# A change to a kernel

A Trainium2 kernel in Tile. Each change is traced through the code before it is run; then its result is given, and at the end why.

## The inputs

From the reference program:

~~~python
D_MODEL = 1024
BATCH = 1
SEQ = 1024
DEPTH = 1
N_ATT_HEADS = 4
ATT_DK = 64
ATT_DV = 2 * ATT_DK
ATT_QK_W = N_ATT_HEADS * 2 * ATT_DK
ATT_V_W = N_ATT_HEADS * ATT_DV
Q_BLOCK = 128
CHUNK = 128
SGU_GROUPS = 4
SGU_GROUP_DIM = 128
SGU_W = SGU_GROUPS * SGU_GROUP_DIM
IN_W = 2 * ATT_QK_W + ATT_V_W + 2 * SGU_W
BRANCH_W = ATT_V_W + SGU_W
N_EXPERTS = 16
CAP_FACTOR = 2
D_FF_EXPERT = 2048
EPS = 1e-6
kernel_name = "hybrid_diffattn_sgu_ec_moe_encoder"
_drawn_inputs = setup_inputs
def setup_inputs(seed: int = 0) -> dict:
    key = jax.random.key(seed)
    ks = jax.random.split(key, 24)
    f32 = jnp.float32
    L, D = DEPTH, D_MODEL
    nrm = lambda k, shape, scale: jax.random.normal(k, shape, f32) * scale
    return {
        "x": jax.random.normal(ks[0], (BATCH, SEQ, D), f32),
        "norm_mix_g": 1.0 + nrm(ks[1], (L, D), 0.02),
        "w_in": nrm(ks[2], (L, D, IN_W), D ** -0.5),
        "w_gate": nrm(ks[3], (L, D, 2 * D), D ** -0.5),
        "b_gate": nrm(ks[4], (L, 2 * D), 0.02),
        "lam_q1": nrm(ks[5], (L, ATT_DK), 0.1),
        "lam_k1": nrm(ks[6], (L, ATT_DK), 0.1),
        "lam_q2": nrm(ks[7], (L, ATT_DK), 0.1),
        "lam_k2": nrm(ks[8], (L, ATT_DK), 0.1),
        "subln_g": 1.0 + nrm(ks[9], (L, ATT_DV), 0.02),
        "sgu_ln_g": 1.0 + nrm(ks[10], (L, SGU_W), 0.02),
        "sgu_ln_b": nrm(ks[11], (L, SGU_W), 0.02),
        "sgu_w": nrm(ks[12], (L, SGU_GROUPS, CHUNK, CHUNK), CHUNK ** -0.5),
        "sgu_b": 1.0 + nrm(ks[13], (L, SGU_GROUPS, CHUNK), 0.02),
        "w_branch": nrm(ks[14], (L, BRANCH_W, D), (BRANCH_W // 2) ** -0.5),
        "w_out": nrm(ks[15], (L, D, D), D ** -0.5),
        "norm_ffn_g": 1.0 + nrm(ks[16], (L, D), 0.02),
        "w_router": nrm(ks[17], (L, D, N_EXPERTS), D ** -0.5),
        "w_e_gate": nrm(ks[18], (L, N_EXPERTS, D, D_FF_EXPERT), D ** -0.5),
        "w_e_up": nrm(ks[19], (L, N_EXPERTS, D, D_FF_EXPERT), D ** -0.5),
        "w_e_down": nrm(ks[20], (L, N_EXPERTS, D_FF_EXPERT, D), D_FF_EXPERT ** -0.5),
        "final_norm_g": 1.0 + nrm(ks[21], (D,), 0.02),
    }
def setup_inputs(seed=0):
    import zlib
    import numpy as np
    out = dict(_drawn_inputs(seed))
    spreads = {}
    factors = {'b_gate': 8.0,
     'lam_q1': 8.0,
     'lam_k2': 3.091,
     'subln_g': 5.011,
     'sgu_ln_g': 6.726,
     'sgu_ln_b': 7.367,
     'sgu_b': 7.644,
     'norm_ffn_g': 4.49,
     'final_norm_g': 2.749}
    for name, (base, spread) in spreads.items():
        noise = np.random.default_rng([zlib.crc32(name.encode()), seed]).standard_normal(out[name].shape)
        drawn = base * np.exp(spread * noise) if base else spread * noise
        out[name] = __import__('jax').numpy.asarray(drawn.astype(out[name].dtype))
    for name, factor in factors.items():
        out[name] = (out[name] * factor).astype(out[name].dtype)
    return out
~~~

## The kernel

This version passes the check below. Lines that stand in the diff are not repeated here, as marked.

~~~python
import math
from contextlib import ExitStack
import concourse.bass as bass
import concourse.tile as tile
from concourse import mybir
from concourse._compat import with_exitstack
F32 = mybir.dt.float32
F32R = mybir.dt.float32r
BF = mybir.dt.bfloat16
I32 = mybir.dt.int32
AF = mybir.ActivationFunctionType
OP = mybir.AluOpType
AX = mybir.AxisListType
S, D = 1024, 1024
H = 4
# ... lines 16 to 22 stand in the diff
    return ap.bitcast(F32)
@with_exitstack
def block_kernel(ctx, tc, x, wpre, wexp, cols, rows, sguw, out):
    nc = tc.nc
    ctx.enter_context(tc.manual_schedule())
# ... lines 28 to 37 stand in the diff
        return psp.tile(list(shape), F32, name=name, tag="t", bufs=2)
    mm = nc.tensor.matmul
    raw, hi, lo = {}, {}, {}
# ... lines 41 to 52 stand in the diff
        nc.vector.tensor_sub(l, r, f32(h))
        hi[i], lo[i] = h, l
    def advance(i, sa, ra):
        while state["load"] <= min(i + ra, NPIECE - 1):
            load(state["load"])
            state["load"] += 1
        while state["split"] <= min(i + sa, NPIECE - 1):
            split(state["split"])
            state["split"] += 1
    def take(i):
        return hi.pop(i), lo.pop(i)
    colt = cst.tile([128, 33 + 128], F32, name="colt")
    nc.gpsimd.dma_start(colt, cols)
    g_mix, b_gate, g_sub, g_ffn = colt[:, 0:8], colt[:, 8:24], colt[:, 24:25], colt[:, 25:33]
    w_r = colt[:, 33:161].rearrange("p (k e) -> p k e", k=8)
    ramp = cst.tile([128, 128], F32, name="ramp")
    nc.gpsimd.iota(ramp, pattern=[[1, 128]], base=0, channel_multiplier=-1,
                   allow_small_or_imprecise_dtypes=True)
    ident = cst.tile([128, 128], F32, name="ident")
    nc.vector.tensor_scalar(ident, ramp, 0.0, None, op0=OP.is_equal)
    tri = cst.tile([128, 128], BF, name="tri")
    nc.vector.tensor_scalar(tri, ramp, 0.0, None, op0=OP.is_ge)
    ones_b = cst.tile([128, 128], BF, name="ones_b")
    nc.vector.memset(ones_b, 1.0)
    ones_f = cst.tile([128, 128], F32, name="ones_f")
    nc.vector.memset(ones_f, 1.0)
    slots_f = cst.tile([128, 128], F32, name="slots_f")
    nc.gpsimd.iota(slots_f, pattern=[[1, 128]], base=1, channel_multiplier=0,
                   allow_small_or_imprecise_dtypes=True)
    stat = cst.tile([128, 8, 8], F32, name="stat")
    acc_d = drm.tile([S, D], F32, name="acc_d")
    h2_d = drm.tile([S, D], F32, name="h2_d")
    gate_d = drm.tile([16, 128, 1024], F32, name="gate_d")
    stk_d = drm.tile([10, 128, 1024], F32R, name="stk_d")
    def bcast_row(t, lo_, n):
        nc.gpsimd.dma_start(t, bass.AP(tensor=rows.tensor, offset=rows.offset + lo_, ap=[[0, 128], [1, n]]))
    def rstd_of(dst, ssq, n, eng=None):
        nc.vector.tensor_scalar(dst, ssq, 1.0 / n, EPS, op0=OP.mult, op1=OP.add)
        nc.vector.reciprocal(dst, dst)
        nc.scalar.activation(dst, dst, AF.Sqrt)
    xt = []
    for t in range(8):
        v = slot([128, 1024], F32, "x")
        nc.sync.dma_start(v, x[t * 128:(t + 1) * 128, :])
# ... lines 97 to 116 stand in the diff
                nc.tensor.transpose(p[:, j * 128:(j + 1) * 128], xt[4 * n + j][:, k * 128:(k + 1) * 128], ident)
            h_, l_ = hT[k][0][:, n * 512:(n + 1) * 512], hT[k][1][:, n * 512:(n + 1) * 512]
            nc.scalar.activation(h_, p, AF.Copy, scale=g_mix[:, k:k + 1])
            nc.vector.scalar_tensor_tensor(l_, p, g_mix[:, k:k + 1], f32(h_), op0=OP.mult, op1=OP.subtract)
    def gemm_t(p, w, rh, halves=(0, 1), cut=lambda w, k: w[:, k * 128:(k + 1) * 128], nk=8):
        wh, wl = w
        for ns in (halves if isinstance(halves[0], tuple) else (halves,)):
            for k in range(nk):
                rhh, rhl = rh[k]
                for a, b, first, last in ((wh, rhh, k == 0, False), (wh, rhl, False, False),
                                          (wl, rhh, False, k == nk - 1)):
                    for n in ns:
                        mm(p[:, n * 512:(n + 1) * 512], cut(a, k), b[:, n * 512:(n + 1) * 512],
                           start=first, stop=last)
    def gemm_n(p, lhs, ws):
        for k in range(8):
            lh, ll = lhs(k)
            wh, wl = ws[k // 2]
            wh, wl = wh[:, (k % 2) * 512:(k % 2 + 1) * 512], wl[:, (k % 2) * 512:(k % 2 + 1) * 512]
# ... lines 136 to 155 stand in the diff
        p = pbig("psn")
        v = slot([128, 2, 512], F32, "sn")
        for j in range(2):
            t = 2 * tp + j
            gemm_n(p[:, j * 512:(j + 1) * 512], col_tok(t), ws)
            nc.scalar.activation(v[:, j], p[:, j * 512:(j + 1) * 512], AF.Gelu, accum_out=stat[:, 2, t:t + 1])
            nc.vector.tensor_scalar(stat[:, 3, t:t + 1], stat[:, 2, t:t + 1], -1.0 / 512, None, op0=OP.mult)
            nc.vector.tensor_scalar(v[:, j], v[:, j], stat[:, 3, t:t + 1], None, op0=OP.add)
            jk = slot([128, 512], F32, "junk")
            nc.scalar.activation(jk, v[:, j], AF.Square, accum_out=stat[:, 4, t:t + 1])
        sn.append(v)
    ws = None
    rstd_of(stat[:, 5, :], stat[:, 4, :], 512)
    for t in range(8):
        v = sn[t // 2][:, t % 2]
        nc.vector.scalar_tensor_tensor(v, v, stat[:, 5, t:t + 1], lng[:, 0], op0=OP.mult, op1=OP.mult)
        nc.vector.tensor_add(v, v, lng[:, 1])
    lam = cst.tile([128, 4], F32, name="lam")
    lj = cst.tile([128, 64], F32, name="lj")
    for j in range(2):
        o = 512 + 128 * j
        nc.vector.scalar_tensor_tensor(lj, sgub[:, o:o + 64], 1.0, sgub[:, o + 64:o + 128], op0=OP.mult,
                                       op1=OP.mult, accum_out=lam[:, j:j + 1])
    def gate_block(b):
        advance(PG + b, SA, RA)
        p = pbig("pg")
        gemm_t(p, take(PG + b), hT)
        g = slot([128, 1024], F32, "gst")
        nc.scalar.activation(g, p, AF.Sigmoid, bias=b_gate[:, b:b + 1])
        nc.gpsimd.dma_start(gate_d[b], g)
    for b in range(2):
        gate_block(b)
    bT = uT
    for g in range(4):
        p = pbig("pz")
        for c in range(8):
            mm(p[:, c * 128:(c + 1) * 128], sn[c // 2][:, c % 2, g * 128:(g + 1) * 128], swt[:, g, :],
               start=True, stop=True)
        z = slot([128, 8, 128], F32, "z")
        nc.vector.tensor_tensor(z, p.rearrange("p (c t) -> p c t", c=8),
                                sgub[:, None, g * 128:(g + 1) * 128].to_broadcast([128, 8, 128]), op=OP.add)
        nc.vector.tensor_mul(uT[g], uT[g], z.rearrange("p c t -> p (c t)"))
    for b in range(2, 16):
        gate_block(b)
# ... lines 200 to 206 stand in the diff
        p = pbig("pv")
        for j in range(2):
            gemm_n(p[:, j * 512:(j + 1) * 512], col_tok(2 * tp + j), ws)
        vh, vl = slot([128, 2, 512], F32R, "vh"), slot([128, 2, 512], F32R, "vl")
        pr = p.rearrange("p (a c) -> p a c", a=2)
        nc.scalar.activation(vh, pr, AF.Copy)
        nc.vector.tensor_sub(vl, pr, f32(vh))
        vv.append((vh, vl))
    ws = None
    stk = {}
    for h in range(H):
        Q = [slot([128, 1024], F32R, f"Q{c}") for c in range(2)]
        K = [slot([128, 1024], F32R, f"K{c}") for c in range(2)]
        LQ = slot([128, 1024], F32R, "LQ")
        LK = slot([128, 1024], F32R, "LK")
        for j, (dst, lw, sc) in enumerate(((Q, LQ, 0.125), (K, LK, 1.0))):
            advance(PQK + 2 * h + j, SA, RA)
            p = pbig("pqk")
            gemm_t(p, take(PQK + 2 * h + j), hT)
            for c in range(2):
                r, o = slice(64 * c, 64 * c + 64), slice(64 - 64 * c, 128 - 64 * c)
                nc.scalar.activation(dst[c][r], p[r], AF.Copy, scale=sc)
                nc.vector.scalar_tensor_tensor(lw[r], p[r], sc, f32(dst[c][r]), op0=OP.mult, op1=OP.subtract)
                nc.gpsimd.dma_start(dst[c][o], dst[c][r] if j == 0 else lw[r])
        st = [Q[0], Q[1], K[0], K[1], LQ]
        if h >= 2:
            for j in range(5):
                nc.gpsimd.dma_start(stk_d[(h - 2) * 5 + j], st[j])
# ... lines 235 to 255 stand in the diff
            r = slice(64 * c, 64 * c + 64)
            qs = slice(qt * 128, qt * 128 + 128)
            for n in range(2):
# ... lines 259 to 321 stand in the diff
        nc.scalar.activation(bh, bT[g], AF.Copy)
        nc.vector.tensor_sub(bl, bT[g], f32(bh))
        bhl.append((bh, bl))
    bT = uT = None
# ... lines 326 to 342 stand in the diff
    def gate_in(b):
        g = slot([128, 1024], F32, "gin")
        nc.sync.dma_start(g, gate_d[b])
        return g
    mx = []
    for dt in range(8):
        if dt % 2 == 0:
            advance(PBS + dt // 2, SA, RA)
            w = take(PBS + dt // 2)
        m = gate_in(8 + dt)
        p = pbig("pys")
        gemm_t(p, w, bhl, nk=4, cut=lambda w, k, o=(dt % 2) * 512: w[:, o + k * 128:o + (k + 1) * 128])
        nc.vector.tensor_mul(m, m, p)
        mx.append(m)
        if dt % 2 == 0:
            subln(dt // 2)
    oT = bhl = None
    mT = []
    for dt in range(8):
        if dt % 2 == 0:
            advance(PBA + dt // 2, SA, RA)
            w = take(PBA + dt // 2)
        ga = gate_in(dt)
        p = pbig("pya")
        gemm_t(p, w, ahl, nk=4, cut=lambda w, k, o=(dt % 2) * 512: w[:, o + k * 128:o + (k + 1) * 128])
        nc.vector.tensor_mul(ga, ga, p)
        nc.vector.tensor_add(ga, ga, mx[dt])
        mx[dt] = None
        mh, ml = slot([128, 1024], F32R, "mh"), slot([128, 1024], F32R, "ml")
        nc.scalar.activation(mh, ga, AF.Copy)
        nc.vector.tensor_sub(ml, ga, f32(mh))
        mT.append((mh, ml))
    ahl = None
    gfb = slot([128, 1024], F32, "gfb")
    bcast_row(gfb, 1792, 1024)
    wr = cst.tile([128, 8, 16], F32, name="wr")
    nc.vector.tensor_tensor(wr, w_r, g_ffn[:, :, None].to_broadcast([128, 8, 16]), op=OP.mult)
    advance(PO, 7, 8)
    wo = [take(PO + k) for k in range(8)]
    aff = cst.tile([128, 8, 16], F32, name="aff")
    topv = None
    theta = cst.tile([16, 1], F32, name="theta")
    def sorted_list(src):
        dst = sml.tile([16, 128], F32, name="srt", bufs=2)
        cur = src
        for r in range(16):
            nc.vector.max(dst[:, 8 * r:8 * r + 8], cur)
            if r < 15:
                nx = sml.tile([16, 128], F32, name="srw", bufs=2)
                nc.vector.match_replace(nx, dst[:, 8 * r:8 * r + 8], cur, -3.0e38)
                cur = nx
        return dst
    def bitonic(m):
        d = 64
        while d:
            nx = sml.tile([16, 128], F32, name="bit", bufs=3)
            a = m.rearrange("p (b two d) -> p b two d", two=2, d=d)
            b = nx.rearrange("p (b two d) -> p b two d", two=2, d=d)
            nc.vector.tensor_tensor(b[:, :, 0], a[:, :, 0], a[:, :, 1], op=OP.max)
            nc.vector.tensor_tensor(b[:, :, 1], a[:, :, 0], a[:, :, 1], op=OP.min)
# ... lines 403 to 409 stand in the diff
        ts = slice(t * 128, t * 128 + 128)
        for k in range(8):
            (mh, ml), (wh, wl) = mT[k], wo[k]
            for a, b, f, l in ((mh, wh, k == 0, False), (mh, wl, False, False), (ml, wh, False, k == 7)):
                for n in range(2):
# ... lines 415 to 432 stand in the diff
        nc.vector.tensor_reduce(rs[:, 2:3], pl, axis=AX.X, op=OP.max)
        nc.vector.scalar_tensor_tensor(rs[:, 3:4], rs[:, 2:3], -1.0, rs[:, 1:2], op0=OP.mult, op1=OP.mult)
# ... lines 435 to 440 stand in the diff
        row = sml.tile([16, 128], F32, name="row", bufs=2)
        nc.vector.tensor_scalar(row, pt, sg, None, op0=OP.mult)
        srt = sorted_list(row)
        if t == 0:
            topv = srt
        else:
            m = sml.tile([16, 128], F32, name="bit", bufs=3)
            nc.vector.scalar_tensor_tensor(m, srt, -1.0, topv, op0=OP.mult, op1=OP.max)
            if t < 7:
# ... lines 450 to 455 stand in the diff
    thb = cst.tile([128, 16], F32, name="thb")
    nc.vector.tensor_copy(thb, pth)
    thbb = thb[:, None, :].to_broadcast([128, 8, 16])
    gt = cst.tile([128, 8, 16], BF, name="gt")
    eq = cst.tile([128, 8, 16], BF, name="eq")
    nc.vector.tensor_tensor(eq, aff, thbb, op=OP.is_equal)
    nc.vector.tensor_tensor(gt, aff, thbb, op=OP.is_gt)
    def prefix(p, m, last):
        mm(p, tri, m, start=True, stop=False)
        for t in range(1, 8):
            mm(p[:, t:, :], ones_b, m[:, t - 1:t, :].to_broadcast([128, 8 - t, 16]), start=False,
               stop=last and t == 7)
    pc = psml("pc", (128, 8, 16))
    prefix(pc, eq, False)
    for t in range(8):
        mm(pc, ones_b, gt[:, t:t + 1, :].to_broadcast([128, 8, 16]), start=False, stop=(t == 7))
    sel = cst.tile([128, 8, 16], BF, name="sel")
    nc.vector.scalar_tensor_tensor(sel, pc, float(CAP), eq, op0=OP.is_le, op1=OP.mult)
    nc.vector.tensor_add(sel, sel, gt)
    pc2 = psml("pc2", (128, 8, 16))
    prefix(pc2, sel, True)
    slotm = cst.tile([128, 8, 16], F32, name="slotm")
    nc.vector.tensor_tensor(slotm, pc2, sel, op=OP.mult)
    aux = cst.tile([128, 8, 16, 5], BF, name="aux")
    tmp = cst.tile([128, 8, 16], F32, name="auxt")
    nc.gpsimd.iota(aux[:, :, :, 0], pattern=[[1, 8], [0, 16]], base=0, channel_multiplier=0,
                   allow_small_or_imprecise_dtypes=True)
    nc.gpsimd.iota(aux[:, :, :, 1], pattern=[[0, 8], [0, 16]], base=0, channel_multiplier=1,
                   allow_small_or_imprecise_dtypes=True)
    nc.vector.tensor_copy(aux[:, :, :, 2], aff)
    nc.vector.tensor_tensor(tmp, aff, aux[:, :, :, 2], op=OP.subtract)
    nc.vector.tensor_copy(aux[:, :, :, 3], tmp)
    nc.vector.tensor_tensor(aux[:, :, :, 4], tmp, aux[:, :, :, 3], op=OP.subtract)
    IDX, GV, XS, XT, HT, GU = {}, {}, {}, {}, {}, {}
    def prep(e):
        oh = slot([128, 8, 128], BF, "oh")
        nc.vector.tensor_tensor(oh, slots_f[:, None, :].to_broadcast([128, 8, 128]),
                                slotm[:, :, e:e + 1].to_broadcast([128, 8, 128]), op=OP.is_equal)
        pa = psml("pa", (128, 8))
        for t in range(8):
            mm(pa[:, 0:5], oh[:, t, :], aux[:, t, e, :], start=(t == 0), stop=(t == 7))
        ax = sml.tile([128, 8], F32, name="ax", bufs=3)
        nc.vector.tensor_copy(ax[:, 0:5], pa[:, 0:5])
        idx = sml.tile([128, 1], I32, name="idx", bufs=3)
        nc.vector.scalar_tensor_tensor(idx, ax[:, 0:1], 128.0, ax[:, 1:2], op0=OP.mult, op1=OP.add)
        nc.vector.tensor_add(ax[:, 5:6], ax[:, 2:3], ax[:, 3:4])
        nc.vector.tensor_add(ax[:, 6:7], ax[:, 5:6], ax[:, 4:5])
        xs = slot([128, 1024], F32, "xs")
        nc.gpsimd.indirect_dma_start(out=xs, out_offset=None, in_=h2_d[:, :],
                                     in_offset=bass.IndirectOffsetOnAxis(ap=idx[:, :1], axis=0))
        IDX[e], GV[e], XS[e] = idx, ax[:, 6:7], xs
    def xst(e):
        xh, xl = slot([128, 8, 128], F32R, "xh"), slot([128, 8, 128], F32R, "xl")
        for j in range(2):
            pt = psml("pxs", (128, 4, 128))
            for k in range(4):
                nc.tensor.transpose(pt[:, k, :], XS[e][:, (4 * j + k) * 128:(4 * j + k + 1) * 128], ident)
            js = slice(4 * j, 4 * j + 4)
            nc.scalar.activation(xh[:, js], pt, AF.Copy)
            nc.vector.tensor_sub(xl[:, js], pt, f32(xh[:, js]))
# ... lines 516 to 526 stand in the diff
                for n in range(2):
                    mm(p[:, n * 512:(n + 1) * 512], a[:, k, :], b[:, n * 512:(n + 1) * 512], start=f, stop=l)
        hh = slot([128, 2, 512], F32, "hh")
        nc.scalar.activation(hh[:, 0], p[:, 0:512], AF.Silu)
# ... lines 531 to 544 stand in the diff
        base = NPRE + (e * 4 + q) * 12 + 8
        for f in range(4):
            advance(base + f, MSA, MRA)
            wh, wl = take(base + f)
            st, en = q == 0 and f == 0, q == 3 and f == 3
            for a, b, s_, l in ((0, wh, st, False), (0, wl, False, False), (1, wh, False, en)):
                for n in range(2):
                    mm(p[:, n * 512:(n + 1) * 512], ht[:, a, f, :], b[:, n * 512:(n + 1) * 512],
                       start=s_, stop=l)
        if q == 3:
            y = slot([128, 1024], F32, "y")
            nc.scalar.activation(y, p, AF.Copy, scale=GV[e])
            nc.gpsimd.indirect_dma_start(out=acc_d[:, :], out_offset=bass.IndirectOffsetOnAxis(
                ap=IDX[e][:, :1], axis=0), in_=y, in_offset=None, compute_op=OP.add)
            Y.pop(e)
    prep(0)
    xst(0)
# ... lines 562 to 575 stand in the diff
    for t in range(8):
        ts = slice(t * 128, t * 128 + 128)
        v = slot([128, 1024], F32, "fx")
        nc.sync.dma_start(v, acc_d[ts, :])
        j = slot([128, 1024], F32, "fj")
        rs = sml.tile([128, 8], F32, name="rs", bufs=3)
        nc.scalar.activation(j, v, AF.Square, accum_out=rs[:, 0:1])
# ... lines 583 to 588 stand in the diff
    w_in, w_gate, w_br, w_out = a["w_in"][0], a["w_gate"][0], a["w_branch"][0], a["w_out"][0]
    def cols(w):
        return [b.reshape(8, 128, 128).transpose(1, 0, 2).reshape(128, 1024)
                for b in np.split(w, w.shape[1] // 128, axis=1)]
    def wide(w):
        return [w[256 * j:256 * j + 256].reshape(2, 128, 512).transpose(1, 0, 2).reshape(128, 1024)
                for j in range(4)]
    def branch(w):
        v = w.reshape(4, 128, 4, 2, 128).transpose(2, 1, 3, 0, 4)
        return [v[j].reshape(128, 1024) for j in range(4)]
    q, k, v, u, s = (w_in[:, 512 * j:512 * j + 512] for j in range(5))
    qk = [m for pair in zip(cols(q), cols(k)) for m in pair]
    pre = cols(u) + wide(s) + cols(w_gate) + wide(v) + qk + branch(w_br[512:]) + branch(w_br[:512]) \
        + [w_out[128 * j:128 * j + 128] for j in range(8)]
    wpre = np.stack(pre)
    ex = np.empty((E, 4, 12, 128, 1024), w_out.dtype)
    gate, up, down = a["w_e_gate"][0], a["w_e_up"][0], a["w_e_down"][0]
    ex[:, :, :8, :, :512] = gate.reshape(E, 8, 128, 4, 512).transpose(0, 3, 1, 2, 4)
    ex[:, :, :8, :, 512:] = up.reshape(E, 8, 128, 4, 512).transpose(0, 3, 1, 2, 4)
    ex[:, :, 8:] = down.reshape(E, 4, 4, 128, 1024)
    colv = np.concatenate([a["norm_mix_g"][0].reshape(8, 128).T, a["b_gate"][0].reshape(16, 128).T,
                           a["subln_g"][0].reshape(1, 128).T, a["norm_ffn_g"][0].reshape(8, 128).T,
                           a["w_router"][0].reshape(8, 128, 16).transpose(1, 0, 2).reshape(128, 128)], axis=1)
    rowv = np.concatenate([a["sgu_ln_g"][0], a["sgu_ln_b"][0], a["sgu_b"][0].reshape(-1),
                           a["lam_q1"][0], a["lam_k1"][0], a["lam_q2"][0], a["lam_k2"][0],
                           a["norm_ffn_g"][0], a["final_norm_g"]])
    sguw = a["sgu_w"][0].transpose(2, 0, 1)
    return [("x", a["x"][0]), ("wpre", wpre), ("wexp", ex.reshape(E * 48, 128, 1024)), ("cols", colv),
            ("rows", rowv), ("sguw", sguw)]
def kernel(**inputs):
    import numpy as _np
    import concourse.bacc as _bacc
    from concourse.bass_utils import run_bass_kernel_spmd as _run
    nc = _bacc.Bacc("TRN2", target_bir_lowering=False, num_devices=1)
    arrays, args = {}, []
    for name, a in _pack(inputs):
        a = _np.ascontiguousarray(a)
        arrays[name] = a
        args.append(nc.dram_tensor(name, a.shape, mybir.dt.from_np(a.dtype), kind="ExternalInput").ap())
    args.append(nc.dram_tensor("out_0", (S, D), F32, kind="ExternalOutput").ap())
    with tile.TileContext(nc) as tc:
        block_kernel(tc, *args)
    r = _run(nc, [arrays], core_ids=[0])
    return r.results[0]["out_0"].reshape(1, S, D)
~~~

## The check

Each version is built for the chip and then run in the instruction-level simulator with its race detector on. The run must end, and the outputs must be finite and agree with the reference within bounds. A version can fail by a data race, a semaphore race, a deadlock, NaN or inf, wrong values, a read of memory that it has not written, or a refusal by the build. The simulator fills memory that was never written with NaN and refuses most reads of bytes that still belong to an earlier tile. Tile gives a tile its slot at its first write; tiles of one tag take their slots in the order in which the code first writes them, while other ready work may be reordered; a deadlock over slots is found when the kernel is built. The race detector takes semaphore waits and drains, with what follows from them, as order. Queue order serves between TensorE's matmuls and transposes, except in the row-tile case below; on another engine it does not order a compute instruction's write after an earlier compute instruction's read, whatever the distance. It also counts as data races, when nothing orders them, two engines on one PSUM bank and 32-partition quadrant, reads included; two matmuls from different row tiles of one tiling mode into one bank and quadrant; and two Pool instructions in which different Q7 cores both read or both write the same 16 partitions, the cores being counted from each operand's start partition. A wait on an engine's compute instruction covers its earlier compute instructions. Most reads of SBUF or PSUM bytes last written under another tensor's name are refused, padding included.

## Change 1, to the kernel above

~~~diff
--- before.py
+++ after.py
@@ -16,7 +16,8 @@
 E, CAP = 16, 128
 EPS = 1e-6
 LAMBDA_INIT = 0.2
-NSLOT = 46
+NSLOT = 37
+NEXTRA = 10
 PU, PS_, PG, PV, PQK, PBS, PBA, PO = 0, 4, 8, 24, 28, 36, 40, 44
 NPRE = 52
 def f32(ap):
@@ -28,10 +29,14 @@
     cst = ctx.enter_context(tc.tile_pool(name="cst", bufs=1))
     big = ctx.enter_context(tc.tile_pool(name="big", bufs=1))
     sml = ctx.enter_context(tc.tile_pool(name="sml", bufs=2))
+    ext = ExitStack()
+    extra = {"pool": ext.enter_context(tc.tile_pool(name="ext0", bufs=1))}
     psp = ctx.enter_context(tc.tile_pool(name="psp", bufs=1, space=bass.MemoryType.PSUM))
     drm = ctx.enter_context(tc.tile_pool(name="drm", bufs=1, space=bass.MemoryType.DRAM))
     def slot(shape, dt, name):
         return big.tile(shape, dt, name=name, tag="s", bufs=NSLOT)
+    def slot2(shape, dt, name):
+        return extra["pool"].tile(shape, dt, name=name, tag="s2", bufs=NEXTRA)
     def pbig(name, shape=(128, 1024)):
         return psp.tile(list(shape), F32, name=name, tag="P", bufs=3)
     def psml(name, shape=(128, 512)):
@@ -41,12 +46,12 @@
     state = {"load": 0, "split": 0}
     NPIECE = NPRE + E * 48
     def load(i):
-        t = slot([128, 1024], F32, "raw")
+        t = (slot2 if i >= NPRE and i % 2 else slot)([128, 1024], F32, "raw")
         src = wpre[i] if i < NPRE else wexp[i - NPRE]
         nc.sync.dma_start(t, src)
         raw[i] = t
     def split(i):
-        h = slot([128, 1024], F32R, "whi")
+        h = (slot2 if PO <= i < NPRE else slot)([128, 1024], F32R, "whi")
         l = slot([128, 1024], F32R, "wlo")
         r = raw.pop(i)
         nc.scalar.activation(h, r, AF.Copy)
@@ -97,20 +102,17 @@
         xt.append(v)
         if t == 3:
             load(0)
-            state["load"] = 1
-    lng = slot([128, 2, 512], F32, "lng")
-    bcast_row(lng, 0, 1024)
-    sgub = slot([128, 768], F32, "sgub")
-    bcast_row(sgub, 1024, 768)
-    swt = slot([128, 4, 128], F32, "swt")
-    nc.gpsimd.dma_start(swt, sguw)
-    hT = [(slot([128, 1024], F32R, "hTh"), slot([128, 1024], F32R, "hTl")) for _ in range(8)]
-    def prep_half(n):
+            load(1)
+            state["load"] = 2
+    hT = [((slot2 if k < 5 else slot)([128, 1024], F32R, "hTh"), (slot2 if k < 5 else slot)([128, 1024], F32R, "hTl"))
+          for k in range(8)]
+    def norm_x(n):
         for t in range(4 * n, 4 * n + 4):
             j = slot([128, 1024], F32, "junk")
             nc.scalar.activation(j, xt[t], AF.Square, accum_out=stat[:, 0, t:t + 1])
             rstd_of(stat[:, 1, t:t + 1], stat[:, 0, t:t + 1], D)
             nc.vector.tensor_scalar(xt[t], xt[t], stat[:, 1, t:t + 1], None, op0=OP.mult)
+    def turn_x(n):
         for k in range(8):
             p = psml("pT") if k % 2 else pbig("pTb", (128, 512))
             for j in range(4):
@@ -136,20 +138,38 @@
             mm(p, lh, wh, start=(k == 0), stop=False)
             mm(p, lh, wl, start=False, stop=False)
             mm(p, ll, wh, start=False, stop=(k == 7))
-    SA, RA = 1, 3
-    prep_half(0)
-    prep_half(1)
+    SA, RA = 2, 5
+    norm_x(0)
+    turn_x(0)
+    advance(PU, 1, 1)
+    w0, w1 = take(PU), take(PU + 1)
+    pu0, pu1 = pbig("pu"), pbig("pu")
+    gemm_t(pu0, w0, hT, halves=(0,))
+    norm_x(1)
+    gemm_t(pu1, w1, hT, halves=(0,))
+    turn_x(1)
+    lng = slot([128, 2, 512], F32, "lng")
+    bcast_row(lng, 0, 1024)
+    sgub = slot([128, 768], F32, "sgub")
+    bcast_row(sgub, 1024, 768)
+    swt = slot([128, 4, 128], F32, "swt")
+    nc.gpsimd.dma_start(swt, sguw)
     uT = []
     for b in range(4):
-        advance(PU + b, SA, RA)
-        p = pbig("pu")
-        gemm_t(p, take(PU + b), hT, halves=((0,), (1,)) if b < 1 else (0, 1))
+        if b < 2:
+            p = (pu0, pu1)[b]
+            gemm_t(p, (w0, w1)[b], hT, halves=(1,))
+        else:
+            advance(PU + b, SA, RA)
+            p = pbig("pu")
+            gemm_t(p, take(PU + b), hT)
         u = slot([128, 1024], F32, "uT")
         nc.scalar.activation(u, p, AF.Gelu)
         uT.append(u)
+    xt = w0 = w1 = None
     def col_tok(t):
         return lambda k: (hT[k][0][:, t * 128:(t + 1) * 128], hT[k][1][:, t * 128:(t + 1) * 128])
-    advance(PS_, 3, 4)
+    advance(PS_, 4, 6)
     ws = [take(PS_ + j) for j in range(4)]
     sn = []
     for tp in range(4):
@@ -200,7 +220,7 @@
     nc.scalar.activation(lam[:, 0:2], lam[:, 0:2], AF.Exp)
     nc.vector.tensor_sub(lam[:, 2:3], lam[:, 1:2], lam[:, 0:1])
     nc.vector.tensor_scalar(lam[:, 2:3], lam[:, 2:3], -LAMBDA_INIT, None, op0=OP.add)
-    advance(PV, 3, 4)
+    advance(PV, 4, 6)
     ws = [take(PV + j) for j in range(4)]
     vv = []
     for tp in range(4):
@@ -235,21 +255,20 @@
         else:
             stk[h] = st
     hT = None
+    ext.close()
+    att = ExitStack()
+    attp = att.enter_context(tc.tile_pool(name="attp", bufs=1))
     oT = []
     steps = [(h, qt) for h in range(H) for qt in range(8)]
-    SC, PR, AA, AT, BIAS, ZZ = {}, {}, {}, {}, {}, {}
-    tabi = cst.tile([128, 1920], F32, name="tabi")
-    nc.gpsimd.iota(tabi, pattern=[[1, 1920]], base=-896, channel_multiplier=-1,
+    PR, AA, AT, ZZ = {}, {}, {}, {}
+    tabs = attp.tile([128, 1920], F32, name="tabs")
+    nc.gpsimd.iota(tabs, pattern=[[1, 1920]], base=-896, channel_multiplier=-1,
                    allow_small_or_imprecise_dtypes=True)
-    nc.scalar.activation(tabi, tabi, AF.Abs)
-    tabs = tabi
-    def st1(i):
+    nc.scalar.activation(tabs, tabs, AF.Abs)
+    ssq = cst.tile([128, 32], F32, name="ssq")
+    def scores(i):
         h, qt = steps[i]
-        if qt == 0:
-            nc.scalar.activation(tabs, tabs, AF.Copy, scale=0.25 if h else -0.25)
         Q0, Q1, K0, K1, LQ = stk[h]
-        zz = sml.tile([128, 8], F32, name="zz", bufs=4)
-        ZZ[i] = zz
         PR[i] = []
         for c, (Qc, Kc) in enumerate(((Q0, K0), (Q1, K1))):
             p = pbig("pS")
@@ -259,63 +278,107 @@
                 ns = slice(n * 512, n * 512 + 512)
                 mm(p[:, ns], Qc[:, qs], Kc[:, ns], start=True, stop=False)
                 mm(p[:, ns], LQ[r, qs], Kc[r, ns], start=False, stop=True)
-            s = slot([128, 1024], F32, "sc")
-            nc.vector.tensor_tensor_reduce(s, p, tabs[:, 896 - qt * 128:1920 - qt * 128], 1.0, -3.0e38,
-                                           op0=OP.add, op1=OP.max, accum_out=zz[:, c:c + 1])
-            nc.vector.tensor_scalar(zz[:, 2 + c:3 + c], zz[:, c:c + 1], -1.0, None, op0=OP.mult)
-            nc.scalar.activation(s, s, AF.Exp, bias=zz[:, 2 + c:3 + c], accum_out=zz[:, 4 + c:5 + c])
-            PR[i].append(s)
-    def st2(i):
-        zz = ZZ.pop(i)
-        p0, p1 = PR.pop(i)
+            PR[i].append(p)
+    def biasmax(i, c):
+        h, qt = steps[i]
+        if c == 0:
+            if qt == 0:
+                nc.scalar.activation(tabs, tabs, AF.Copy, scale=0.25 if h else -0.25)
+            ZZ[i] = sml.tile([128, 8], F32, name="zz", bufs=4)
+        zz = ZZ[i]
+        s = slot([128, 1024], F32, "sc")
+        nc.vector.tensor_tensor_reduce(s, PR[i][c], tabs[:, 896 - qt * 128:1920 - qt * 128], 1.0, -3.0e38,
+                                       op0=OP.add, op1=OP.max, accum_out=zz[:, c:c + 1])
+        nc.vector.tensor_scalar(zz[:, 2 + c:3 + c], zz[:, c:c + 1], -1.0, None, op0=OP.mult)
+        PR[i][c] = s
+    def expo(i, c):
+        zz, s = ZZ[i], PR[i][c]
+        nc.scalar.activation(s, s, AF.Exp, bias=zz[:, 2 + c:3 + c], accum_out=zz[:, 4 + c:5 + c])
+    def recips(i):
+        zz = ZZ[i]
         nc.vector.reciprocal(zz[:, 6:8], zz[:, 4:6])
         nc.vector.tensor_scalar(zz[:, 7:8], zz[:, 7:8], lam[:, 2:3], None, op0=OP.mult)
-        nc.scalar.activation(p0, p0, AF.Copy, scale=zz[:, 6:7])
-        nc.vector.scalar_tensor_tensor(p0, p1, zz[:, 7:8], p0, op0=OP.mult, op1=OP.add)
+        nc.scalar.activation(PR[i][0], PR[i][0], AF.Copy, scale=zz[:, 6:7])
+    def combine(i):
+        p0, p1 = PR.pop(i)
+        nc.vector.scalar_tensor_tensor(p0, p1, ZZ.pop(i)[:, 7:8], p0, op0=OP.mult, op1=OP.add)
         AA[i] = p0
-    def st3(i):
+    def turn(i):
+        a = AA[i]
+        p = pbig("pA", (128, 8, 128))
+        for k in range(8):
+            nc.tensor.transpose(p[:, k, :], a[:, k * 128:(k + 1) * 128], ident)
+        AA[i] = p
+    def a_hi(i):
+        qt = steps[i][1]
+        if qt % 4 == 0:
+            AT[0] = attp.tile([128, 8, 512], F32R, name="aTh", bufs=1)
+            AT[1] = attp.tile([128, 8, 512], F32R, name="aTl", bufs=1)
+        q4 = (qt % 4) * 128
+        nc.scalar.activation(AT[0][:, :, q4:q4 + 128], AA[i], AF.Copy)
+    def a_lo(i):
+        q4 = (steps[i][1] % 4) * 128
+        nc.vector.tensor_sub(AT[1][:, :, q4:q4 + 128], AA.pop(i), f32(AT[0][:, :, q4:q4 + 128]))
+    def av(i):
         h, qt = steps[i]
-        a = AA.pop(i)
-        if qt % 4 == 0:
-            AT[0] = [slot([128, 2, 512], F32R, "aTh") for _ in range(4)]
-            AT[1] = [slot([128, 2, 512], F32R, "aTl") for _ in range(4)]
-        q4 = (qt % 4) * 128
+        if qt % 4 != 3:
+            return
+        if qt == 3:
+            oT.append(slot([128, 1024], F32, "oT"))
+        p = psml("pO")
+        hs = slice(h * 128, h * 128 + 128)
+        for k in range(8):
+            vh, vl = vv[k // 2][0][:, k % 2, hs], vv[k // 2][1][:, k % 2, hs]
+            ah, al = AT[0][:, k, :], AT[1][:, k, :]
+            mm(p, vh, ah, start=(k == 0), stop=False)
+            mm(p, vl, ah, start=False, stop=False)
+            mm(p, vh, al, start=False, stop=(k == 7))
+        o = oT[h][:, (qt // 4) * 512:(qt // 4) * 512 + 512]
+        nc.scalar.activation(o, p, AF.Copy)
+        sq = slot([128, 512], F32, "sq")
+        nc.scalar.activation(sq, p, AF.Square)
+        p2 = psml("pq", (128, 4))
         for j in range(4):
-            p = psml("pA")
-            for kk in range(2):
-                k = 2 * j + kk
-                nc.tensor.transpose(p[:, kk * 128:(kk + 1) * 128], a[:, k * 128:(k + 1) * 128], ident)
-            pr = p[:, 0:256].rearrange("p (a q) -> p a q", a=2)
-            th, tl = AT[0][j][:, :, q4:q4 + 128], AT[1][j][:, :, q4:q4 + 128]
-            nc.scalar.activation(th, pr, AF.Copy)
-            nc.vector.tensor_sub(tl, pr, f32(th))
-        if qt % 4 == 3:
-            if qt == 3:
-                oT.append(slot([128, 1024], F32, "oT"))
-            p = psml("pO")
-            hs = slice(h * 128, h * 128 + 128)
-            for k in range(8):
-                vh, vl = vv[k // 2][0][:, k % 2, hs], vv[k // 2][1][:, k % 2, hs]
-                ah, al = AT[0][k // 2][:, k % 2, :], AT[1][k // 2][:, k % 2, :]
-                mm(p, vh, ah, start=(k == 0), stop=False)
-                mm(p, vh, al, start=False, stop=False)
-                mm(p, vl, ah, start=False, stop=(k == 7))
-            nc.scalar.activation(oT[h][:, (qt // 4) * 512:(qt // 4) * 512 + 512], p, AF.Copy)
-            if qt == 7:
-                stk.pop(h)
-                if h < 2:
-                    stk[h + 2] = [slot([128, 1024], F32R, f"ST{j}") for j in range(5)]
-                    for j in range(5):
-                        nc.gpsimd.dma_start(stk[h + 2][j], stk_d[h * 5 + j])
+            mm(p2[:, j:j + 1], sq[:, j * 128:(j + 1) * 128], ones_f[:, 0:1], start=True, stop=True)
+        nc.vector.tensor_copy(ssq[:, h * 8 + (qt // 4) * 4:h * 8 + (qt // 4) * 4 + 4], p2)
+        if qt == 7:
+            stk.pop(h)
+            if h < 2:
+                stk[h + 2] = [slot([128, 1024], F32R, f"ST{j}") for j in range(5)]
+                for j in range(5):
+                    nc.gpsimd.dma_start(stk[h + 2][j], stk_d[h * 5 + j])
     n = len(steps)
-    for i in range(-1, n + 1):
+    scores(0)
+    biasmax(0, 0)
+    expo(0, 0)
+    biasmax(0, 1)
+    expo(0, 1)
+    for i in range(n + 1):
+        if i > 0:
+            av_i = i - 2
+        if i < n:
+            recips(i)
         if i + 1 < n:
-            st1(i + 1)
-        if 0 <= i < n:
-            st2(i)
-        if 0 <= i - 1 < n:
-            st3(i - 1)
+            scores(i + 1)
+        if i > 0:
+            turn(i - 1)
+        if i + 1 < n:
+            biasmax(i + 1, 0)
+            expo(i + 1, 0)
+            biasmax(i + 1, 1)
+        if i > 0:
+            a_hi(i - 1)
+        if i + 1 < n:
+            expo(i + 1, 1)
+        if i < n:
+            combine(i)
+        if i > 0:
+            a_lo(i - 1)
+            av(i - 1)
     vv = None
+    att.close()
+    moe = ExitStack()
+    extra["pool"] = moe.enter_context(tc.tile_pool(name="ext1", bufs=1))
     bhl = []
     for g in range(4):
         bh, bl = slot([128, 1024], F32R, "bh"), slot([128, 1024], F32R, "bl")
@@ -326,17 +389,15 @@
     g_sub8 = cst.tile([128, 1], F32, name="g_sub8")
     nc.vector.tensor_scalar(g_sub8, g_sub, 1.0 - LAMBDA_INIT, None, op0=OP.mult)
     ahl = []
+    rstd_of(ssq, ssq, 128)
     def subln(h):
         ah, al = slot([128, 1024], F32R, "ah"), slot([128, 1024], F32R, "al")
         sq = slot([128, 1024], F32, "sq")
-        nc.scalar.activation(sq, oT[h], AF.Square)
         p = pbig("pss")
-        for n in range(2):
-            mm(p[:, n * 512:(n + 1) * 512], ones_f, sq[:, n * 512:(n + 1) * 512], start=True, stop=True)
-        nc.vector.tensor_scalar(sq, p, 1.0 / 128, EPS, op0=OP.mult, op1=OP.add)
-        nc.vector.reciprocal(sq, sq)
-        nc.scalar.activation(sq, sq, AF.Sqrt)
-        nc.vector.scalar_tensor_tensor(sq, oT[h], g_sub8, sq, op0=OP.mult, op1=OP.mult)
+        for j in range(8):
+            nc.tensor.transpose(p[:, j * 128:(j + 1) * 128], ssq[:, h * 8 + j:h * 8 + j + 1].to_broadcast([128, 128]),
+                                ident)
+        nc.vector.scalar_tensor_tensor(sq, oT[h], g_sub8, p, op0=OP.mult, op1=OP.mult)
         nc.scalar.activation(ah, sq, AF.Copy)
         nc.vector.tensor_sub(al, sq, f32(ah))
         ahl.append((ah, al))
@@ -403,7 +464,8 @@
             m = nx
             d //= 2
         return m
-    for t in range(8):
+    X2, RS = {}, {}
+    def out_mm(t):
         xr = slot([128, 1024], F32, "xr")
         nc.sync.dma_start(xr, x[t * 128:(t + 1) * 128, :])
         p = pbig("po")
@@ -415,18 +477,28 @@
                     mm(p[:, n * 512:(n + 1) * 512], a[:, ts], b[:, n * 512:(n + 1) * 512], start=f, stop=l)
         nc.vector.tensor_add(xr, xr, p)
         nc.gpsimd.dma_start(acc_d[ts, :], xr)
+        X2[t] = xr
+    def norm2(t):
+        ts = slice(t * 128, t * 128 + 128)
+        xr = X2[t]
         h2 = slot([128, 1024], F32, "h2")
         rs = sml.tile([128, 8], F32, name="rs", bufs=3)
         nc.scalar.activation(h2, xr, AF.Square, accum_out=rs[:, 0:1])
         rstd_of(rs[:, 1:2], rs[:, 0:1], D)
         nc.vector.scalar_tensor_tensor(h2, xr, rs[:, 1:2], gfb, op0=OP.mult, op1=OP.mult)
         nc.gpsimd.dma_start(h2_d[ts, :], h2)
+        RS[t] = rs
+    RT = {}
+    def route_a(t):
+        xr = X2[t]
         xT = slot([128, 8, 128], F32, "xT")
-        for j in range(2):
-            pt = psml("pxT", (128, 4, 128))
-            for k in range(4):
-                nc.tensor.transpose(pt[:, k, :], xr[:, (4 * j + k) * 128:(4 * j + k + 1) * 128], ident)
-            nc.scalar.activation(xT[:, 4 * j:4 * j + 4, :], pt, AF.Copy)
+        pt = pbig("pxT", (128, 8, 128))
+        for k in range(8):
+            nc.tensor.transpose(pt[:, k, :], xr[:, k * 128:(k + 1) * 128], ident)
+        nc.scalar.activation(xT, pt, AF.Copy)
+        RT[t] = xT
+    def route_b(t):
+        rs, xT = RS.pop(t), RT.pop(t)
         pl = psml("pl", (128, 16))
         for k in range(8):
             mm(pl, xT[:, k, :], wr[:, k, :], start=(k == 0), stop=(k == 7))
@@ -435,6 +507,9 @@
         nc.scalar.activation(aff[:, t, :], pl, AF.Exp, bias=rs[:, 3:4], scale=rs[:, 1:2], accum_out=rs[:, 4:5])
         nc.vector.reciprocal(rs[:, 5:6], rs[:, 4:5])
         nc.vector.tensor_scalar(aff[:, t, :], aff[:, t, :], rs[:, 5:6], None, op0=OP.mult)
+        RT[t] = None
+    def route_c(t):
+        nonlocal topv
         pt = psml("paT", (16, 128))
         nc.tensor.transpose(pt, aff[:, t, :], ident)
         sg = 1.0 if t == 0 else -1.0
@@ -450,6 +525,18 @@
                 topv = bitonic(m)
             else:
                 nc.vector.tensor_reduce(theta, m, axis=AX.X, op=OP.min)
+    for t in range(10):
+        if t < 8:
+            out_mm(t)
+        if 1 <= t < 9:
+            route_a(t - 1)
+            norm2(t - 1)
+            if t == 8:
+                route_b(7)
+        if 2 <= t:
+            if t < 9:
+                route_b(t - 2)
+            route_c(t - 2)
     mT = wo = None
     pth = psml("pth", (128, 16))
     nc.tensor.transpose(pth, theta.to_broadcast([16, 128]), ident[:16, :16])
@@ -516,11 +603,13 @@
         XS.pop(e)
         XT[e] = (xh, xl)
     MSA, MRA = 6, 24
-    def gu(e, q):
+    def gu(e, q, mid):
         xh, xl = XT[e]
         p = pbig("pgu")
         base = NPRE + (e * 4 + q) * 12
         for k in range(8):
+            if k == 4:
+                mid()
             advance(base + k, MSA, MRA)
             wh, wl = take(base + k)
             for a, b, f, l in ((xh, wh, k == 0, False), (xh, wl, False, False), (xl, wh, False, k == 7)):
@@ -531,14 +620,17 @@
         nc.vector.tensor_mul(hh[:, 1], hh[:, 0], p[:, 512:1024])
         HT[e, q] = hh
     Y = {}
-    def down(e, q):
-        hh = HT.pop((e, q))
+    def turn_h(e, q):
+        hh = HT[e, q]
         pt = psml("pht", (128, 4, 128))
         for f in range(4):
             nc.tensor.transpose(pt[:, f, :], hh[:, 1, f * 128:(f + 1) * 128], ident)
         ht = slot([128, 2, 4, 128], F32R, "ht")
         nc.scalar.activation(ht[:, 0], pt, AF.Copy)
         nc.vector.tensor_sub(ht[:, 1], pt, f32(ht[:, 0]))
+        HT[e, q] = ht
+    def down(e, q):
+        ht = HT.pop((e, q))
         if q == 0:
             Y[e] = pbig("py")
         p = Y[e]
@@ -562,14 +654,18 @@
     prev = None
     for e in range(E):
         for q in range(4):
-            gu(e, q)
-            if q == 0 and e + 1 < E:
-                prep(e + 1)
-            if q == 2 and e + 1 < E:
-                xst(e + 1)
+            def mid():
+                if prev:
+                    turn_h(*prev)
+                if q == 2 and e + 1 < E:
+                    xst(e + 1)
+                if q == 0 and e + 1 < E:
+                    prep(e + 1)
+            gu(e, q, mid)
             if prev:
                 down(*prev)
             prev = (e, q)
+    turn_h(*prev)
     down(*prev)
     gn = slot([128, 1024], F32, "gn")
     bcast_row(gn, 2816, 1024)
@@ -583,6 +679,7 @@
         rstd_of(rs[:, 1:2], rs[:, 0:1], D)
         nc.vector.scalar_tensor_tensor(j, v, rs[:, 1:2], gn, op0=OP.mult, op1=OP.mult)
         nc.scalar.dma_start(out[ts, :], j)
+    moe.close()
 def _pack(inputs):
     import numpy as np
     a = {k: np.asarray(v) for k, v in inputs.items()}
~~~

### Trace

1. Hunks in order.
- `NSLOT` 46→37; new tag "s2" with 10 slots (pools ext0, ext1).
- `load` and `split`: odd expert pieces and the w_out hi halves go to `slot2`.
- Prologue: `hT[0..4]` in "s2"; `prep_half` split in two; `pu0`, `pu1` (tag "P", bufs 3) opened before `turn_x(1)`; SA, RA = 2, 5.
- `advance(PS_, 4, 6)`, `advance(PV, 4, 6)`.
- Attention: ext0 closed, pool attp (tabs, aTh, aTl); scores stay in "P"; `pA` moves to "P"; new `ssq`, `pq`; new loop order.
- `subln` uses `rstd_of(ssq)` and broadcast transposes.
- Routing split into `out_mm`, `norm2`, `route_a/b/c`; loop of 10; `pxT` in "P".
- MoE: `mid()` at k==4, `turn_h`, `moe.close()`.

2. Pool order. `ext0` is opened before `psp` and `drm` and closed while they are open. Those pools are in other memories. In SBUF it is the latest pool, and attp and ext1 follow one at a time. The Trainium skill does not say how `cst` tiles created later are placed.

3. SBUF total per partition. "s" 37×4096 = 151,552; ext0 or ext1 40,960; attp 7,680+16,384+16,384 = 40,448. The old total was 46×4096+7,680 = 196,096. The new one is 192,512, plus 128 B of `ssq`. The total shrinks.

4. Tag "P" in the prologue. Write order: pTb×4, pu0, pu1, then four pTb (k=0,2,4,6). pu0 and pu1 hold two slots until their Gelu. Each pTb takes the third slot and is freed by its own activation and `scalar_tensor_tensor`, which depend on nothing later. Each half of pu0 is its own bank, with `start=first` at k=0, so half 1 does not clear half 0's bits. `turn_x(1)` reads xt[4..7] after `norm_x(1)`.

5. Pieces. `state["load"]=2`; `advance(PU,1,1)` splits 0 and 1, and both are taken. b=2 loads to 7 and splits to 4. `advance(PS_,4,6)` splits to 8. Every `take` finds its piece.

6. Does "s" fit in 37 slots before attention? hT holds 6 in "s".
- PS_: uT 4, lng/sgub/swt 3, pieces 4..8 10, raw 2, sn 4, junk 1: 30.
- Gates: 6+4, three pieces 6, raw 3, gst 1, sn 4, lng/sgub/swt 3, z 1: 28.
- PV: 6+4, pieces 24..28 10, raw 2, vv 8: 30.
- QK at h=2, j=1: hT 6, uT 4, vv 8, stk[0..1] 10 give 28. Q0, Q1, LQ add 3: 31. Pieces 33, 34, 35 add 6 in program order: 37. Raw 36..38 would make 40 before K0, K1, LK.

This exceeds 37 if allocation follows the code strictly.

7. Can that excess resolve? Tiles of one tag are first written in code order, so a write waits for a release by work that must not itself wait on a later write.
- `advance(32,2,5)` at h=2, j=0 leaves loads to 37 and splits to 34. Live: base 28, pieces 32, 33, 34 (6), raw 35, 36, 37 (3): 37.
- At h=1, j=1 the base is 18+5 = 23, plus Q0, Q1, LQ of head 1: 26. `advance(31)` gives pieces 31, 32, 33 (6) and raw 34, 35, 36 (3): 35.
- Piece 31 is freed by its gemm (33). K0, LK, K1 are written (36). LK is read only by the copy DMAs into `dst[c][o]` and then freed: 35 = 28+4+3.
- `advance(32)`: load 37 gives 36; `whi` 34 gives 37; `wlo` 34 needs a 38th slot while raw 34 is still to be read by `tensor_sub(l, r, f32(h))`.

8. What can free a slot at that point? Live tiles: hT 6, uT 4, vv 8, stk 10, pieces 32 and 33 (4), raw 34..37 (4), whi 34 (1): 37. The gemm of piece 32 reads only piece 32 and hT and writes a "P" tile. It does not depend on wlo 34. If the scheduler runs it early, two slots come free: wlo 34 is written (36) and raw 34 freed (35). Under `tc.manual_schedule()` each engine keeps its written order, but the gemm is TensorE's and the blocked write of wlo 34 is VectorE's, so this escape exists.

9. Continuing with that escape.
- After wlo 34: 28 + pieces 33, 34 (4) + raw 35, 36, 37 (3) = 35.
- The "P" tile of piece 33 can be written too (three slots): its gemm frees two more, 33. Q0, LQ, Q1 give 36.
- Load 38 gives 37. whi 35 needs a slot. The gemm of piece 34 needs a third "P" slot, which is free, so 35. Then whi 36, wlo 37, raw 35 freed: 36.
- K0 gives 37. LK needs a slot. p32 was freed, so the gemm of piece 35 runs and frees two piece tiles and the six of hT: 29, then LK 30 and K1 31.
- The spill DMAs then free five tiles, and LK a sixth.

So it survives only if TensorE runs two gemms ahead of code order. In the passing version the same point held 16+4+8+10 = 38 as base. With SA=1, RA=3: piece 32 (2), raw 33, 34, 35 (3), piece 33 (2) gives 45, within 46. At j=1: 38+3+2 (piece 33), raw 34, 35, 36, piece 34: 48. So the passing version also needed a gemm traced after a blocked write: the gemm of piece 33 ahead of split 34. The escape by one gemm is therefore real.

10. Head 3. `advance(34)` loads 39 and splits 36; live 28 + piece 36 (2) + raw 37..39 (3) = 33, plus Q set 36. Load 40 gives 37. whi 37 needs a slot. Pieces 34 and 35 are already counted as freed. Holders: hT (read only by those gemms, so all 6 are free once gemm 35 has run). With hT released the count is 31 and the write proceeds. The chain holds.

11. Attention, tag "s". uT 4, vv 8, stk 10, pieces 36, 37 (4), raw 38..40 (3): 29. Up to four oT, the live sc tiles (AA(i−1), two of i, two of i+1, with AA freed by `turn`) and sq give about 37 to 38 at peak. At h=2, `stk.pop` no longer refills, and oT is at most 2 while refills happen. Tight, but `combine` and `turn` free tiles without new "s" writes.

12. Attention, tag "P". Trip i writes p0, p1, pA. pA(i−1) is freed by `a_hi` and `a_lo` in the same trip; p0 and p1 by `biasmax`. Three are live. The `tabs` rescale for head h+1 comes after both `biasmax` calls of (h,7). aTh with bufs=1 is reallocated at qt=4 after `av(3)` has read it. `ssq` columns h*8+0..7 are all written before `rstd_of`. Four N=1 matmuls with `start=True` in one bank accumulate nothing.

13. w_out stage. `advance(PO,7,8)` puts whi 44..51 in "s2" (8). Earlier advances load to PBA+3+5 = 48 and split 44 and 45, with ext1 already open. In "s": mT 16, wlo 8, gfb, raw 52: 26, plus xr ×3, xT ×2, h2.

14. Routing order. At t=8 the code calls `route_b(7)` before `route_b(6)`. `RS[7]` and `RT[7]` exist. rs has 6 and 7 live of 3. `route_c` runs 0..7 in order, each after its `aff[:, t]` is written. `X2` keeps references only.

15. MoE. Raw lookahead of 18 unsplit pieces: 9 in "s2" of 10, 9 in "s". Seven split pieces give 14; xh/xl 4, xs, hh, ht, y, oh give about 33. `prep(e+1)` at q=0 precedes `down(e−1,3)`: idx and ax of e−1, e, e+1 are live, exactly bufs=3. "P" holds pgu plus py; the previous pgu is already freed. `turn_h` precedes each `down`.

16. Weighing. No race, unwritten read or illegal operand follows from the printed lines; the step-0 transpose operand has a like use with `theta`. The riskiest place is tag "s" at heads 2 and 3, over in code order and closed only by `gemm_t(p, take(PQK + 2 * h + j), hT)` running early. The passing version needed a lead of one gemm; this one needs a lead of two. A slot deadlock at build is the main risk; a pass is slightly more likely, since the blocked writes have releasing work that depends on none of them.

Verdict before the run: it passes the check (chance of passing: 52 in 100).

### Result

The version deadlocked.

~~~text
DeadlockException: Deadlock detected!
Tile raw_5994 (needed by I-5995, InstDMACopy from kernel.py::51) is waiting for a slot of tag 's2' of pool 'ext1' (bufs=10); all of that tag's slots are held by raw_5954, raw_5958, raw_5962, raw_5966, raw_5970, raw_5974, raw_5978, raw_5982, raw_5986, raw_5990.
If the tiles on a line above must be live at the same time, raise bufs= for their tag or give some of them another tag.
  line 726, in kernel: with tile.TileContext(nc) as tc:
~~~

## Trying a fix

The message puts ten raw tiles in "s2" of ext1 and an eleventh waiting at the load's `dma_start`. Their numbers rise by four, two per load, so no split is traced between them. After `advance(PO, 7, 8)` piece 52 is loaded; `advance(52, 6, 24)` then loads 53..76 before splitting 52. Odd pieces 53..71 fill ten slots, and 73 waits for split 53, which comes later. The `slot2` choice in `load` set this off. Step 15 counted only steady state. It recurs: `gu(0, 1)` begins with loads to 83 and splits to 65, then loads 84..88 before split 66, so 67..87 are eleven odd pieces. A repair must bound the unsplit window at every load. A warm-up before the loop would cure only the first burst, so `advance` is the place.

~~~diff
--- before.py
+++ after.py
@@ -60,4 +60,7 @@
     def advance(i, sa, ra):
         while state["load"] <= min(i + ra, NPIECE - 1):
+            while state["load"] - state["split"] >= 2 * NEXTRA:
+                split(state["split"])
+                state["split"] += 1
             load(state["load"])
             state["load"] += 1
~~~

After each load at most 20 consecutive pieces are unsplit, hence at most ten odd ones. A forced split stays at or below piece i+4, within the later target i+6, and earlier stages never reach the bound. The remaining risk is tag "s": ten even raws or fewer, up to 22 split tiles including four waiting down pieces, and xh, xl, hh, ht bring the transient to exactly 37. That fits without slack; values or races not reached before may still fail. Chance of passing: 75 in 100.

The patched version passed the check.

The run confirms that no slot deadlock is left; the patched version was not run on a chip. The patch cures the fault. The try's "A repair must bound the unsplit window at every load" is too strict: by count, `NEXTRA = 12` would hold the twelve odd pieces of the first trip and the eleven of a later jump (not run, and whether SBUF has room for it was not counted). Look-ahead stays at `MRA` = 24, but a burst's last loads are traced after some splits. The forecast's peak of 37 was not measured, and its sum does not hold: ten raws, 22 split tiles and one each of `xh`, `xl`, `hh` and `ht` give 36, and the list leaves out `xs`, `oh`, `y` and the next expert's `xh` and `xl`.

## Why change 1 failed

The rules that decide the case: tiles of one tag are first written in code order, as the check's text says, under `tc.manual_schedule()` each engine issues its instructions in the order written, and so a tile may wait for a slot that only an instruction later in the code frees. Where that instruction cannot run ahead of the blocked write, the tiles of the tag that are live before it have to fit. Here it could not, by inference from the printed lines: `whi` of piece 53 is in tag "s" behind raws 74 and 76, and their loads stand behind the blocked load of 73 on `nc.sync`. `advance` has its load loop above its split loop. Before the change these loads went to "s": 25 raw tiles among 46 slots.

On a chip. The build stops while the instructions are being ordered, so no program exists and nothing reaches a chip.

The trace in hindsight. Step 15 went wrong: "Raw lookahead of 18 unsplit pieces: 9 in "s2" of 10". It took `MRA` minus `MSA` as the peak and never ran the first trip, although step 13 had already reached raw 52.

Even in steady state a step of one peaks at 19 pieces, up to 10 odd, before its split. Each new `gu` jumps from base+7 to base+12, which the step did not count either; that second overflow was never run alone. "Seven split pieces give 14" omits the four pieces awaiting `down`; eleven give 22.

Step 16 placed the risk in tag "s" at heads 2 and 3. The patched version keeps `NSLOT = 37` and that code and passes, so steps 6 to 10 describe no fault.

To carry over. When a change moves prefetched tiles into a small tag, count that tag's tiles at the end of the load loop, before any split. Do so on the first trip and wherever the index jumps, not only in the steady state.
